# A change to a kernel

A Trainium2 kernel in raw Bass. Each change is traced through the code before it is run; then its result is given, and at the end why.

## The inputs

From the reference program:

~~~python
D_MODEL = 1024
BATCH = 1
SEQ = 2048
DEPTH = 1
DEC_BATCH = 8
DEC_SEQ = 8
PAST_LEN = 2048
PAGE_SIZE = 128
HEAD_DIM = 64
N_HEADS = D_MODEL // HEAD_DIM
N_HEADS_A = N_HEADS // 2
N_HEADS_B = N_HEADS - N_HEADS_A
D_A = N_HEADS_A * HEAD_DIM
D_B = N_HEADS_B * HEAD_DIM
N_IN = 3 * D_A + 3 * D_B + N_HEADS_A
_SPLITS = (D_A, 2 * D_A, 3 * D_A, 3 * D_A + D_B, 3 * D_A + 2 * D_B, 3 * D_A + 3 * D_B)
ROPE_DIM = HEAD_DIM // 4
ROPE_THETA = 500000.0
D_FF = 4 * D_MODEL
DILATED_PAIRS = ((128, 1), (512, 4), (2048, 16))
WIN_MAX = 2048
MAX_DIL = 16
Q_BLOCK = 128
RMS_EPS = 1e-6
NEG_INF = -1e30
FORGET_BIAS = 8.0
kernel_name = 'hybrid_fox_dilated_decoder_step'
_drawn_inputs = setup_inputs
def setup_inputs(seed: int = 0) -> dict:
    key = jax.random.key(seed)
    ks = jax.random.split(key, 20)
    n_pages = PAST_LEN // PAGE_SIZE
    n_used = DEC_BATCH * n_pages
    n_pool = n_used + n_used // 4
    wb = min(WIN_MAX, PAST_LEN)
    nrm = jax.random.normal
    f32 = jnp.float32
    return {
        'x_prompt': nrm(ks[0], (BATCH, SEQ, D_MODEL), f32),
        'x_sample': nrm(ks[1], (DEC_BATCH, DEC_SEQ, D_MODEL), f32),
        'cache_k': nrm(ks[2], (DEPTH, n_pool, PAGE_SIZE, N_HEADS_A, HEAD_DIM), f32),
        'cache_v': nrm(ks[3], (DEPTH, n_pool, PAGE_SIZE, N_HEADS_A, HEAD_DIM), f32),
        'cache_logf': jax.nn.log_sigmoid(FORGET_BIAS + 0.5 * nrm(ks[4], (DEPTH, n_pool, PAGE_SIZE, N_HEADS_A), f32)),
        'state_win_k': nrm(ks[5], (DEPTH, DEC_BATCH, wb, N_HEADS_B, HEAD_DIM), f32),
        'state_win_v': nrm(ks[6], (DEPTH, DEC_BATCH, wb, N_HEADS_B, HEAD_DIM), f32),
        'page_table': jax.random.permutation(ks[7], n_pool)[:n_used].reshape(DEC_BATCH, n_pages).astype(jnp.int32),
        'g_attn': 1.0 + 0.02 * nrm(ks[8], (DEPTH, D_MODEL), f32),
        'w_in': nrm(ks[9], (DEPTH, D_MODEL, N_IN), f32) * D_MODEL ** -0.5,
        'b_f': FORGET_BIAS + 0.1 * nrm(ks[10], (DEPTH, N_HEADS_A), f32),
        'g_qa': 1.0 + 0.02 * nrm(ks[11], (DEPTH, HEAD_DIM), f32),
        'g_ka': 1.0 + 0.02 * nrm(ks[12], (DEPTH, HEAD_DIM), f32),
        'g_qb': 1.0 + 0.02 * nrm(ks[13], (DEPTH, HEAD_DIM), f32),
        'g_kb': 1.0 + 0.02 * nrm(ks[14], (DEPTH, HEAD_DIM), f32),
        'w_o': nrm(ks[15], (DEPTH, D_MODEL, D_MODEL), f32) * D_MODEL ** -0.5,
        'g_mlp': 1.0 + 0.02 * nrm(ks[16], (DEPTH, D_MODEL), f32),
        'w_up': nrm(ks[17], (DEPTH, D_MODEL, D_FF), f32) * D_MODEL ** -0.5,
        'w_down': nrm(ks[18], (DEPTH, D_FF, D_MODEL), f32) * D_FF ** -0.5,
    }
def setup_inputs(seed=0):
    import zlib
    import numpy as np
    out = dict(_drawn_inputs(seed))
    spreads = {}
    factors = {'cache_logf': 8.0,
     'g_attn': 2.923,
     'g_qa': 8.0,
     'g_ka': 3.126,
     'g_qb': 8.0,
     'g_kb': 2.927,
     'g_mlp': 3.181}
    for name, (base, spread) in spreads.items():
        noise = np.random.default_rng([zlib.crc32(name.encode()), seed]).standard_normal(out[name].shape)
        drawn = base * np.exp(spread * noise) if base else spread * noise
        out[name] = __import__('jax').numpy.asarray(drawn.astype(out[name].dtype))
    for name, factor in factors.items():
        out[name] = (out[name] * factor).astype(out[name].dtype)
    return out
~~~

## The kernel

This version passes the check below. Parts that the changes do not touch are left out, as marked.

~~~python
from contextlib import ExitStack
import numpy as np
import concourse.bass as bass
from concourse import mybir
F32 = mybir.dt.float32
F32R = mybir.dt.float32r
BF16 = mybir.dt.bfloat16
I32 = mybir.dt.int32
ALU = mybir.AluOpType
ACT = mybir.ActivationFunctionType
AX_X = mybir.AxisListType.X
ds = bass.ds
P = 128
D_MODEL = 1024
# ... lines 15 to 21 left out
D_G = HEADS * HD
# ... lines 23 to 25 left out
N_TILES = TILES + 1
ROWS = N_TILES * P
N_SAMPLE = DEC_BATCH * DEC_SEQ
N_FA = HEADS
# ... lines 30 to 32 left out
class Phase:
# ... lines 34 to 47 left out
    def sem(self, name):
        self.held.append(self.nc.alloc_semaphore(f"{self.name}_{name}"))
# ... lines 50 to 70 left out
PASS_COLS = 2 * D_G
W_COLS = PASS_COLS + N_FA
def project(nc, c, dram):
    w_in = dram["w_in"]
    pieces = [[(0, 2 * D_G, D_G), (D_G, 5 * D_G, D_G + N_FA)],
              [(0, 0, PASS_COLS)],
              [(0, 3 * D_G, PASS_COLS)]]
    dests = [(dram["v_a"], dram["v_b"]), (dram["q_a"], dram["k_a"]), (dram["q_b"], dram["k_b"])]
    PAIRS = TILES // 2
    width = [W_COLS, PASS_COLS, PASS_COLS]
    with Phase(nc, "proj") as ph:
        w_in_slot = ph.sb("w_raw", [P, 2, W_COLS])
        w_hi = ph.sb("w_hi", [P, 2, KC * W_COLS], F32R)
        w_lo = ph.sb("w_lo", [P, 2, KC * W_COLS], F32R)
        x_in = ph.sb("x_in", [P, 2, D_MODEL])
        xg = ph.sb("xg", [P, D_MODEL])
        x_hi = ph.sb("x_hi", [P, 2, D_MODEL], F32R)
        x_lo = ph.sb("x_lo", [P, 2, D_MODEL], F32R)
        z = ph.sb("z", [P, 2, PASS_COLS])
        sq = ph.sb("sq", [P, W_COLS])
        junk = ph.sb("junk", [P, W_COLS])
        zt_more = ph.sb("zt", [P, 2, PASS_COLS])
        zt_hi = [junk[:, 0:PASS_COLS], zt_more[:, 0, :]]
        zt_lo = [xg[:, :], zt_more[:, 1, :]]
        w_raw = [w_in_slot[:, 0, :], w_in_slot[:, 1, :], sq[:, :], junk[:, :]]
        W_SLOTS = len(w_raw)
        gains = ph.sb("gains", [P, 2, 2, HD])
        g_attn = ph.sb("g_attn", [P, KC])
        b_f = ph.sb("b_f", [P, N_FA])
        rope = ph.sb("rope", [P, 2, N_TILES, 16])
        turn = ph.sb("turn", [P, 2, 16, 16])
        sums = ph.sb("sums", [P, N_TILES])
        mean = ph.sb("mean", [P, N_TILES])
        rstd = ph.sb("rstd", [P, N_TILES])
        head_sum = ph.sb("head_sum", [P, 16])
        head_mean = ph.sb("head_mean", [P, 16])
        head_rstd = ph.sb("head_rstd", [P, 16])
        minus_half = ph.sb("minus_half", [P, 16])
        fa = ph.sb("fa", [P, N_TILES * N_FA])
        lf_t = ph.sb("lf_t", [P, 5, N_TILES * N_FA])
        t_ps = [ph.ps(f"t{j}", [P, D_MODEL]) for j in range(2)]
        z_ps = [ph.ps(f"z{j}", [P, PASS_COLS]) for j in range(2)]
        consts = ph.sem("consts")
        pool_set = ph.sem("pool_set")
        w_loaded = ph.sems("w_loaded", 4)
        w_hi_done = ph.sem("w_hi_done")
        w_split = ph.sem("w_split")
        x_loaded = ph.sems("x_loaded")
        x_turned = ph.sem("x_turned")
        squared = ph.sem("squared")
        mean_done = ph.sem("mean_done")
        rstd_done = ph.sem("rstd_done")
        xg_done = ph.sem("xg_done")
        hi_done = ph.sem("hi_done")
        lo_done = ph.sem("lo_done")
        xt_kept = ph.sems("xt_kept")
        xt_loaded = ph.sems("xt_loaded")
        product = ph.sem("product")
        z_out = ph.sem("z_out")
        fa_out = ph.sem("fa_out")
        sq_z = ph.sem("sq_z")
        hsum = ph.sem("hsum")
        hmean = ph.sem("hmean")
        hrstd = ph.sem("hrstd")
        z_normed = ph.sem("z_normed")
        z_gained = ph.sem("z_gained")
        turned = ph.sem("turned")
        z_final = ph.sem("z_final")
        z_sent = ph.sems("z_sent")
        zt_turned = ph.sem("zt_turned")
        zt_hi_done = ph.sem("zt_hi_done")
        zt_lo_done = ph.sem("zt_lo_done")
        zt_sent = ph.sems("zt_sent")
        lf = ph.sem("lf")
        lf_exp = ph.sem("lf_exp")
        lf_sent = ph.sem("lf_sent")
        before_done = ph.sem("before_done")
        c_summed = ph.sem("c_summed")
        c_out = ph.sem("c_out")
# ... lines 150 to 155 stand in the diff
        def xt_use(p, i, j):
            return (N_TILES * (p - 1) + j) // 2 + i
        def zt_at(p, i, j):
            r = TILES * (p - 1) + 2 * i + j
            return r, r % 2, r // 2
        def w_slot(p, k):
            return k % W_SLOTS if p == 0 else 0
        def w_arrived(eng, p, k):
            if p == 0:
                eng.wait_ge(w_loaded[k % W_SLOTS], 16 * 2 * (k // W_SLOTS + 1))
            else:
                eng.wait_ge(w_loaded[0], 16 * (2 * KC // W_SLOTS + KC * (p - 1) + 1 + k))
        def w_part(w, p, k):
            return w[:, p % 2, ds(k * W_COLS, width[p])]
        @block.sync
        def _(sp):
            def load_w(p, k):
                for d0, s0, n in pieces[p]:
                    sp.dma_start(w_raw[w_slot(p, k)][:, d0:d0 + n], w_in[ds(k * P, P), s0:s0 + n])\
                        .then_inc(w_loaded[w_slot(p, k)], 16)
            def load_x(t, i, j):
                n, slot, _use = at(0, i, j)
                sp.wait_ge(x_turned, n + 1)
                sp.wait_ge(squared, n + 1)
                sp.dma_start(x_in[:, slot, :], dram["x"][ds(t * P, P), :]).then_inc(x_loaded[slot], 16)
            def keep_xt(i, j):
                n, slot, _use = at(0, i, j)
                sp.wait_ge(hi_done, n + 1)
                sp.wait_ge(lo_done, n + 2)
                rows = ds((2 * i + j) * P, P)
                sp.dma_start(dram["xt"][0, rows, :], x_hi[:, slot, :].bitcast(F32)).then_inc(xt_kept[slot], 16)
                sp.dma_start(dram["xt"][1, rows, :], x_lo[:, slot, :].bitcast(F32)).then_inc(xt_kept[slot], 16)
            def load_xt(p, i, j):
                n, slot, _use = at(p, i, j)
                sp.wait_ge(product, n + 1)
                rows = ds((2 * i + j) * P, P)
                sp.dma_start(x_hi[:, slot, :].bitcast(F32), dram["xt"][0, rows, :]).then_inc(xt_loaded[slot], 16)
                sp.dma_start(x_lo[:, slot, :].bitcast(F32), dram["xt"][1, rows, :]).then_inc(xt_loaded[slot], 16)
            def store_z(p, i, j):
                n, slot, _use = at(p, i, j)
                if p == 0:
                    sp.wait_ge(z_out, 4 + 2 * (n + 1))
                else:
                    sp.wait_ge(z_final, n - N_TILES + 1)
                for q in range(2):
                    sp.dma_start(dests[p][q][ds((2 * i + j) * P, P), :],
                                 z[:, slot, q * D_G:(q + 1) * D_G]).then_inc(z_sent[slot], 16)
            def store_zt(p, i, j):
                r, slot, _use = zt_at(p, i, j)
                sp.wait_ge(zt_lo_done, r + 3)
                cols = ds((2 * i + j) * P, P)
                for half, tile in ((0, zt_hi), (1, zt_lo)):
                    sp.dma_start(dram["zt"][half, p - 1, :, cols].rearrange("(b p) t -> p b t", p=P),
                                 tile[slot].rearrange("p (b t) -> p b t", t=P)).then_inc(zt_sent[slot], 16)
            sp.sem_inc(x_turned, 2)
            sp.sem_inc(squared, 2)
            for slot in range(2):
                sp.sem_inc(z_sent[slot], 32)
                sp.sem_inc(zt_sent[slot], 32)
            load_x(0, 0, 0)
            load_x(1, 0, 1)
            for k in range(W_SLOTS):
                load_w(0, k)
            sp.dma_start(g_attn[:, :], dram["g_attn"]).then_inc(consts, 16)
            sp.dma_start(b_f[:, :], dram["b_f"].partition_broadcast(P)).then_inc(consts, 16)
            for n, name in enumerate(("g_qa", "g_ka", "g_qb", "g_kb")):
                sp.dma_start(gains[:, n // 2, n % 2, :],
                             dram[name].partition_broadcast(P)).then_inc(consts, 16)
            for n, name in enumerate(("rope_cos", "rope_sin")):
                sp.dma_start(rope[:, n, :, :],
# ... lines 226 to 244 left out
            sp.wait_ge(xt_kept[1], 32 * PAIRS)
            load_xt(1, 0, 0)
            store_z(0, PAIRS - 1, 1)
            load_xt(1, 0, 1)
            store_z(0, PAIRS, 0)
            sp.wait_ge(lf, LF_STEPS)
            sp.dma_start(dram["logf"].rearrange("(t p) h -> p t h", p=P),
                         c["logf"][:, :].rearrange("p (t h) -> p t h", h=HEADS)).then_inc(lf_sent, 16)
            for p in (1, 2):
                for j in range(2):
                    if p == 2 and j == 0:
                        store_zt(1, PAIRS - 1, 1)
                    load_xt(p, 0, j + 2)
                    store_z(p, 0, j)
                if p == 1:
                    sp.wait_ge(w_split, KC * 2)
                    load_w(2, 0)
                    sp.wait_ge(c_out, 2)
                    sp.dma_start(dram["negc"].rearrange("h (a n) -> h a n", a=2), x_in[0:HEADS, :, :])\
                        .then_inc(c_sent, 16)
                for i in range(1, PAIRS - 1):
                    for j in range(2):
                        store_zt(p, i, j - 2)
                        load_xt(p, i, j + 2)
                        store_z(p, i, j)
                    if p == 1:
                        sp.wait_ge(w_split, KC * 2 + i)
                        load_w(2, i)
                store_zt(p, PAIRS - 1, -2)
                load_xt(p, PAIRS, 0)
                store_z(p, PAIRS - 1, 0)
                if p == 1:
                    sp.wait_ge(w_split, KC * 2 + PAIRS - 1)
                    load_w(2, PAIRS - 1)
                store_zt(p, PAIRS - 1, -1)
                if p == 1:
                    load_xt(2, 0, 0)
                store_z(p, PAIRS - 1, 1)
                store_zt(p, PAIRS - 1, 0)
                if p == 1:
                    load_xt(2, 0, 1)
                store_z(p, PAIRS, 0)
            store_zt(2, PAIRS - 1, 1)
            uses = 3 * N_TILES
            sp.wait_ge(z_sent[0], 32 + 32 * ((uses + 1) // 2))
            sp.wait_ge(z_sent[1], 32 + 32 * (uses // 2))
            for slot in range(2):
                sp.wait_ge(zt_sent[slot], 32 + 32 * TILES)
            sp.wait_ge(lf_sent, 16)
            sp.wait_ge(c_sent, 16)
        @block.scalar
        def _(act):
            def hi_w(p, k):
                w_arrived(act, p, k)
                act.activation(w_part(w_hi, p, k), w_raw[w_slot(p, k)][:, 0:width[p]],
                               ACT.Copy).then_inc(w_hi_done, 1)
            def hi_x(i, j):
                n, slot, use = at(0, i, j)
                act.wait_ge(x_loaded[slot], 16 * (use + 1))
                act.wait_ge(squared, n + 2)
                act.activation(junk[:, 0:D_MODEL], x_in[:, slot, :], ACT.Square,
                               accum_out=sums[:, ds(2 * i + j, 1)]).then_inc(squared, 1)
                act.wait_ge(xg_done, 2 * (n + 1))
                act.wait_ge(product, n + 1)
                if use > 0:
                    act.wait_ge(xt_kept[slot], 32 * use)
                act.activation(x_hi[:, slot, :], xg[:, :], ACT.Copy).then_inc(hi_done, 1)
            def scale(p, i, j):
                n, slot, use = at(p, i, j)
                if p == 0:
# ... lines 315 to 323 stand in the diff
                    for q in range(2):
                        act.activation(sq[:, q * D_G:(q + 1) * D_G], z[:, slot, q * D_G:(q + 1) * D_G],
                                       ACT.Square).then_inc(sq_z, 1)
            def hi_zt(p, i, j):
                r, slot, use = zt_at(p, i, j)
                act.wait_ge(zt_turned, r + 1)
                act.wait_ge(zt_sent[slot], 32 * (use + 1))
                act.activation(zt_hi[slot].bitcast(F32R), t_ps[slot][:, :], ACT.Copy).then_inc(zt_hi_done, 1)
            act.sem_inc(z_out, 4)
            for k in range(KC):
                hi_w(0, k)
            act.wait_ge(w_split, KC)
            hi_x(0, 0)
            hi_x(0, 1)
            scale(0, 0, 0)
            hi_x(0, 2)
# ... lines 340 to 347 stand in the diff
            scale(0, PAIRS, 0)
            act.wait_ge(lf, 2)
            act.activation(lf_t[:, 1, :], lf_t[:, 0, :], ACT.Exp).then_inc(lf_exp, 1)
            for p in (1, 2):
                if p == 2:
                    hi_zt(1, PAIRS - 1, 1)
                scale(p, 0, 0)
                scale(p, 0, 1)
                if p == 1:
                    hi_w(2, 0)
                for i in range(1, PAIRS):
                    hi_zt(p, i, -2)
                    scale(p, i, 0)
                    hi_zt(p, i, -1)
                    scale(p, i, 1)
                    if p == 1:
                        hi_w(2, i)
                hi_zt(p, PAIRS, -2)
                scale(p, PAIRS, 0)
            hi_zt(2, PAIRS - 1, 1)
        @block.gpsimd
        def _(pool):
            pool.sem_inc(lo_done, 1)
            pool.memset(minus_half[:, :], -0.5).then_inc(pool_set, 1)
            pool.wait_ge(consts, 16 * 8)
            for g in range(2):
                pool.tensor_scalar(gains[:, g, 0, :], gains[:, g, 0, :], HD ** -0.5, None,
                                   ALU.mult).then_inc(pool_set, 1)
            pool.wait_ge(pool_set, 3)
            def lo_x(i, j):
                n, slot, _use = at(0, i, j)
                pool.wait_ge(mean_done, n + 1)
                pool.tensor_tensor(rstd[:, ds(2 * i + j, 1)], mean[:, ds(2 * i + j, 1)],
                                   minus_half[:, 0:1], ALU.pow).then_inc(rstd_done, 1)
                pool.wait_ge(hi_done, n + 1)
                pool.tensor_tensor(x_lo[:, slot, :], xg[:, :], x_hi[:, slot, :].bitcast(F32),
                                   ALU.subtract).then_inc(lo_done, 1)
            def norm(p, i, j):
                n, slot, _use = at(p, i, j)
                m = n - N_TILES
                zs = z[:, slot, :]
                pool.wait_ge(z_out, 4 + 2 * (n + 1))
                pool.wait_ge(hmean, m + 1)
                pool.tensor_tensor(head_rstd[:, :], head_mean[:, :], minus_half[:, :],
                                   ALU.pow).then_inc(hrstd, 1)
                pool.wait_ge(z_normed, m + 1)
                for q in range(2):
                    part = zs[:, q * D_G:(q + 1) * D_G].rearrange("p (h d) -> p h d", d=HD)
                    last = q == 1 and p == 1
                    op = pool.tensor_tensor(part, part, gains[:, p - 1, q:q + 1, :].to_broadcast([P, HEADS, HD]),
                                            ALU.mult)
                    op.then_inc(z_final if last else z_gained, 1)
                if p == 1:
                    return
                b = m - N_TILES
                pool.wait_ge(z_gained, N_TILES + 2 * (b + 1))
                zh = zs.rearrange("p (h d) -> p h d", d=HD)
                def table(a, d0, d1):
                    return rope[:, a, ds(2 * i + j, 1), d0:d1].to_broadcast([P, 16, d1 - d0])
                pool.tensor_tensor(turn[:, 0, :, :], zh[:, :, 0:16], table(0, 0, 16), ALU.mult).then_inc(turned, 1)
                pool.tensor_tensor(turn[:, 1, :, 0:8], zh[:, :, 8:16], table(1, 0, 8), ALU.mult).then_inc(turned, 1)
                pool.tensor_tensor(turn[:, 1, :, 8:16], zh[:, :, 0:8], table(1, 8, 16), ALU.mult)\
                    .then_inc(turned, 1)
                pool.wait_ge(turned, 3 * (b + 1))
                pool.tensor_tensor(zh[:, :, 0:16], turn[:, 0, :, :], turn[:, 1, :, :], ALU.add)\
                    .then_inc(z_final, 1)
            for i in range(0, PAIRS):
                for j in range(2):
                    lo_x(i, j)
            lo_x(PAIRS, 0)
            for p in (1, 2):
                for i in range(0, PAIRS):
                    for j in range(2):
                        norm(p, i, j)
                norm(p, PAIRS, 0)
        @block.vector
        def _(dve):
            def lo_w(p, k):
                dve.wait_ge(w_hi_done, KC * p + k + 1)
                dve.tensor_tensor(w_part(w_lo, p, k), w_raw[w_slot(p, k)][:, 0:width[p]],
                                  w_part(w_hi, p, k).bitcast(F32), ALU.subtract).then_inc(w_split, 1)
            def gain_x(i, j):
                n, slot, _use = at(0, i, j)
                dve.wait_ge(x_turned, n + 3)
                dve.wait_ge(lo_done, n + 1)
                for q in range(2):
                    dve.tensor_tensor(xg[:, q * 512:(q + 1) * 512].rearrange("p (k m) -> p k m", m=P),
                                      t_ps[slot][:, q * 512:(q + 1) * 512].rearrange("p (k m) -> p k m", m=P),
                                      g_attn[:, 4 * q:4 * q + 4].unsqueeze(2).to_broadcast([P, 4, P]),
                                      ALU.mult).then_inc(xg_done, 1)
            def mean_x(i, j):
                n, _slot, _use = at(0, i, j)
                dve.wait_ge(squared, n + 3)
                dve.tensor_scalar(mean[:, ds(2 * i + j, 1)], sums[:, ds(2 * i + j, 1)], 1.0 / D_MODEL, EPS,
                                  ALU.mult, ALU.add).then_inc(mean_done, 1)
            def forget(i, j):
# ... lines 444 to 450 stand in the diff
                n, slot, _use = at(p, i, j)
                m = n - N_TILES
                dve.wait_ge(sq_z, 2 * (m + 1))
                dve.tensor_reduce(head_sum[:, :], sq[:, 0:PASS_COLS].rearrange("p (h d) -> p h d", d=HD),
                                  AX_X, ALU.add).then_inc(hsum, 1)
                dve.wait_ge(hsum, m + 2)
                dve.tensor_scalar(head_mean[:, :], head_sum[:, :], 1.0 / HD, EPS, ALU.mult, ALU.add)\
                    .then_inc(hmean, 1)
                dve.wait_ge(hrstd, m + 1)
                zh = z[:, slot, :].rearrange("p (h d) -> p h d", d=HD)
                dve.tensor_tensor(zh, zh, head_rstd[:, :].unsqueeze(2).to_broadcast([P, 16, HD]), ALU.mult)\
                    .then_inc(z_normed, 1)
            def lo_zt(p, i, j):
                r, slot, _use = zt_at(p, i, j)
                dve.wait_ge(zt_hi_done, r + 1)
                dve.tensor_tensor(zt_lo[slot].bitcast(F32R), t_ps[slot][:, :], zt_hi[slot],
                                  ALU.subtract).then_inc(zt_lo_done, 1)
            dve.sem_inc(fa_out, 2)
            dve.sem_inc(hsum, 1)
            dve.sem_inc(zt_lo_done, 2)
            for k in range(KC):
                lo_w(0, k)
            dve.wait_ge(consts, 16 * 8)
            for j in range(2):
                gain_x(0, j)
                mean_x(0, j)
            for i in range(0, PAIRS - 1):
                for j in range(2):
                    forget(i, j)
                    gain_x(i, j + 2)
                    mean_x(i, j + 2)
                lo_w(1, i)
            forget(PAIRS - 1, 0)
            gain_x(PAIRS, 0)
            mean_x(PAIRS, 0)
            forget(PAIRS - 1, 1)
            lo_w(1, PAIRS - 1)
            forget(PAIRS, 0)
            step = [0]
            def chain(op):
                op.then_inc(lf, 1)
                step[0] += 1
                dve.wait_ge(lf, step[0])
            t = [lf_t[:, a, :] for a in range(5)]
            dve.wait_ge(fa_out, 2 + N_TILES)
            chain(dve.tensor_scalar(t[2], fa[:, :], -1.0, None, ALU.mult))
            chain(dve.tensor_tensor(t[0], fa[:, :], t[2], ALU.min))
            dve.wait_ge(lf_exp, 1)
            chain(dve.tensor_scalar(t[2], t[1], 2.0, None, ALU.add))
            chain(dve.reciprocal(t[3], t[2]))
            chain(dve.tensor_tensor(t[2], t[1], t[3], ALU.mult))
            chain(dve.tensor_tensor(t[3], t[2], t[2], ALU.mult))
            chain(dve.tensor_scalar(t[4], t[3], 2.0 / 15, None, ALU.mult))
            for k in (13, 11, 9, 7, 5, 3):
                chain(dve.scalar_tensor_tensor(t[4], t[4], 2.0 / k, t[3], ALU.add, ALU.mult))
            chain(dve.scalar_tensor_tensor(t[4], t[4], 2.0, t[2], ALU.add, ALU.mult))
            chain(dve.scalar_tensor_tensor(c["logf"][:, :], fa[:, :], 0.0, t[4], ALU.min, ALU.subtract))
            assert step[0] == LF_STEPS
            before, logf = c["before"], c["logf"]
            dve.memset(before[:, 0:HEADS], 0.0).then_inc(before_done, 1)
            for t in range(1, TILES):
                dve.wait_ge(before_done, t)
                dve.tensor_tensor(before[:, t * HEADS:(t + 1) * HEADS], before[:, (t - 1) * HEADS:t * HEADS],
                                  logf[:, (t - 1) * HEADS:t * HEADS], ALU.add).then_inc(before_done, 1)
            for p in (1, 2):
                if p == 2:
                    lo_zt(1, PAIRS - 1, 1)
                heads(p, 0, 0)
                heads(p, 0, 1)
                if p == 1:
                    dve.wait_ge(c_summed, 1)
                    for j in range(2):
                        dve.tensor_scalar(x_in[0:HEADS, j, :], t_ps[j][0:HEADS, :], -1.0, None,
                                          ALU.mult).then_inc(c_out, 1)
                    lo_w(2, 0)
                for i in range(1, PAIRS):
                    lo_zt(p, i, -2)
                    heads(p, i, 0)
                    lo_zt(p, i, -1)
                    heads(p, i, 1)
                    if p == 1:
                        lo_w(2, i)
                lo_zt(p, PAIRS, -2)
                heads(p, PAIRS, 0)
            lo_zt(2, PAIRS - 1, 1)
        @block.tensor
        def _(pe):
            def turn_x(i, j):
# ... lines 539 to 544 stand in the diff
                mm.then_inc(x_turned, 1)
            def products(p, i, j, first=False, between=None):
                n, slot, _use = at(p, i, j)
                if p == 0:
                    pe.wait_ge(hi_done, n + 1)
                    pe.wait_ge(lo_done, n + 2)
# ... lines 551 to 562 stand in the diff
                    for out, w0, cols in parts:
                        ws = slice(k * W_COLS + w0, k * W_COLS + w0 + cols)
                        pe.matmul(out, x_hi[:, slot, xs], w_hi[:, p % 2, ws], start=(k == 0), stop=False)
                        pe.matmul(out, x_hi[:, slot, xs], w_lo[:, p % 2, ws], start=False, stop=False)
                        mm = pe.matmul(out, x_lo[:, slot, xs], w_hi[:, p % 2, ws], start=False,
                                       stop=(k == KC - 1))
                mm.then_inc(product, 1)
            def turn_z(p, i, j):
                n, zslot, _use = at(p, i, j)
                r, slot, _u = zt_at(p, i, j)
                pe.wait_ge(z_final, n - N_TILES + 1)
                pe.wait_ge(zt_lo_done, r + 1)
                for k in range(KC):
                    mm = pe.transpose(t_ps[slot][:, k * P:(k + 1) * P], z[:, zslot, k * P:(k + 1) * P],
                                      c["ident"][:, :])
                mm.then_inc(zt_turned, 1)
            def sum_logf():
                pe.wait_ge(fa_out, 2 + N_TILES)
                pe.wait_ge(before_done, TILES)
                for t in range(TILES):
                    out = t_ps[t // 8][0:HEADS, t % 8 * P:(t % 8 + 1) * P]
                    hs = slice(t * HEADS, (t + 1) * HEADS)
                    pe.matmul(out, c["logf"][:, hs], c["upto"][:, :], start=True, stop=False)
                    mm = pe.matmul(out, c["before"][:, hs], c["ones"][:, :], start=False, stop=True)
                mm.then_inc(c_summed, 1)
            pe.sem_inc(product, 2)
            turn_x(0, 0)
            products(0, 0, 0, first=True, between=lambda: turn_x(0, 1))
            products(0, 0, 1, between=lambda: turn_x(0, 2))
            for i in range(1, PAIRS):
                products(0, i, 0, between=lambda: turn_x(i, 1))
                products(0, i, 1, between=lambda: turn_x(i, 2))
            products(0, PAIRS, 0)
            for p in (1, 2):
                pe.wait_ge(w_split, KC * (p + 1))
                products(p, 0, 0, between=(lambda: turn_z(1, PAIRS - 1, 1)) if p == 2 else None)
                products(p, 0, 1)
                if p == 1:
                    sum_logf()
                    pe.wait_ge(c_out, 2)
                for i in range(1, PAIRS):
                    for j in range(2):
                        products(p, i, j, between=lambda: turn_z(p, i, j - 2))
                products(p, PAIRS, 0, between=lambda: turn_z(p, PAIRS, -2))
            turn_z(2, PAIRS - 1, 1)
PT_BANKS = 3
PT_SLOTS = 4
O_SLOTS = 4
MAX_SLOTS = 8
S_COLS = 2048
HEAD_GROUPS = 2 * TILES // 4
class Count:
    def __init__(self, sem, n):
        self.sem, self.n = sem, n
    def start(self, eng):
        eng.sem_inc(self.sem, 2 * self.n)
    def wait(self, eng, h, k):
        eng.wait_ge(self.sem, self.n * h + 2 * self.n + k + 1)
def last_user(used, k):
    for back in range(1, len(used) + 1):
        if used[(k - back) % len(used)] & used[k]:
            return k - back
    raise ValueError("nothing used it")
def forgetting_steps():
    steps = []
    for i in range(TILES):
        w = (i + 1) * P
        steps.append([dict(q0=i * P, d=1, k0=0, w=w, p=(i % 2) * S_COLS, v=list(range(i + 1)), o=i)])
    return steps
def dilated_units():
    units, base = [], 0
    for d in (1, 4, 16):
        nb = SEQ // d // P
        for r in range(d):
            for n in range(nb):
                at = base + r * nb + n
                q0 = n * P * d + r
                if n:
                    units.append(dict(q0=q0, d=d, k0=q0 - P * d, w=2 * P, v=[at - 1, at], o=at))
                else:
                    units.append(dict(q0=q0, d=d, k0=q0, w=P, v=[at], o=at))
# ... lines 644 to 655 left out
def attend(nc, c, dram, dilated):
# ... lines 657 to 662 left out
    for s, step in enumerate(steps):
        width = sum(u["w"] for u in step)
        first_piece.append(len(pieces))
# ... lines 666 to 668 left out
    first_piece.append(NQ)
    groups = []
    first_group, last_group = [], []
    for s, step in enumerate(steps):
        blocks = [(u, b) for u in range(len(step)) for b in range(step[u]["w"] // P)]
        first_group.append(len(groups))
        groups += [(s, blocks[k:k + 4]) for k in range(0, len(blocks), 4)]
        last_group.append(len(groups) - 1)
# ... lines 677 to 691 left out
    with Phase(nc, "dil" if dilated else "fox") as ph:
# ... lines 693 to 704 left out
        t_ps = [ph.ps(f"t{k}", [P, 4 * P]) for k in range(PT_BANKS)]
# ... lines 706 to 727 left out
            before = ph.sb("before", [P, TILES * HEADS])
# ... lines 729 to 736 left out
        def branch_views(tile, hh, cols):
            out = []
            for b, d in enumerate((1, 4, 16) if dilated else (1,)):
                nb = SEQ // d // P
                for r in range(1 if d in (1, 16) else d):
                    t0 = b * TILES + r * nb
                    n = nb if d != 16 else d
                    out.append((tile[:, hh, t0:t0 + n, 0:cols], b, d, r))
# ... lines 745 to 816 left out
        def copy_group(eng, i, hh, b):
            h = 2 * i + hh
            turned.wait(eng, h, b)
            bank = t_ps[b % PT_BANKS]
# ... lines 821 to 829 left out
            if copier[b] == 0:
                op = nc.scalar.activation(to, bank[:, 0:n], ACT.Copy)
# ... lines 832 to 951 left out
        def _(pe):
# ... lines 953 to 959 left out
            def turn_head(i, hh):
# ... lines 961 to 964 left out
                for b in range(HEAD_GROUPS):
                    bank_free(h, b)
                    src = q_in if b < HEAD_GROUPS // 2 else k_in
                    for k in range(4):
                        mm = pe.transpose(t_ps[b % PT_BANKS][:, k * P:(k + 1) * P],
# ... lines 970 to 984 left out
            def turn_group(i, hh, g):
# ... lines 986 to 990 left out
                for k, (u, blk) in enumerate(blocks):
                    p0 = steps[s][u]["p"] + blk * P
                    mm = pe.transpose(t_ps[b % PT_BANKS][:, k * P:(k + 1) * P], p_sb[:, p0:p0 + P], c["ident"][:, :])
# ... lines 994 to 1045 left out
def fox_plan():
    plan = [dict(low=[], turn=[], back=[]) for _ in range(NT_FOX)]
    def spread(pieces, first, last, ahead):
        for n, q in enumerate(pieces):
            plan[first + n * (last + 1 - first) // len(pieces)]["low"].append((ahead, q))
# ... lines 1051 to 1053 left out
    plan[35]["turn"].append((1, 0))
    plan[1]["turn"].append((0, 1))
    plan[9]["turn"].append((0, 2))
    plan[21]["turn"].append((0, 3))
    plan[1]["back"].append((-1, MACROS - 1))
    for m in range(MACROS - 1):
        plan[FOX_BASE[m + 1] + 1]["back"].append((0, m))
    return plan
def attend_fox(nc, c, dram):
# ... lines 1063 to 1066 left out
    with Phase(nc, "fox") as ph:
# ... lines 1068 to 1136 left out
        def _(sp):
            def load(h):
                hh = h % 2
                q_rows, k_rows = slice(h * HD, (h + 1) * HD), slice(D_G + h * HD, D_G + (h + 1) * HD)
# ... lines 1141 to 1205 left out
        def _(act):
            def out_copy(h, m):
# ... lines 1208 to 1210 left out
                act.activation(oT[:, n % 2, :], o_ps[n % 2][0:HD + 1, :], ACT.Copy).then_inc(o_out.sem, 1)
# ... lines 1212 to 1374 left out
def sample_attend(nc, c, dram, dilated):
# ... lines 1376 to 1388 left out
    with Phase(nc, "sdil" if dilated else "sfox") as ph:
        k_in = ph.sb("k_in", [P, 2, NT, D_G])
        v_in = ph.sb("v_in", [P, 2, NT, D_G])
# ... lines 1392 to 1395 left out
        new_in = ph.sb("new_in", [2 * DEC_SEQ, 2, D_G])
        v_new = ph.sb("v_new", [DEC_SEQ, 2, D_G])
# ... lines 1398 to 1406 left out
        t_ps = [ph.ps(f"t{k}", [P, 4 * P]) for k in range(2)]
        m_ps = ph.ps("m", [P, 512])
        o_ps = ph.ps("o", [P, D_G])
# ... lines 1410 to 1420 left out
            after = ph.sb("after", [P, P])
# ... lines 1422 to 1527 left out
        def copy_tile(eng, i, x):
# ... lines 1529 to 1534 left out
            src = t_ps[x % 2][:, :].rearrange("p (j m) -> p j m", m=P)
            if copier[x] == 0:
                nc.scalar.activation(to, src, ACT.Copy).then_inc(copied[0].sem, 1)
# ... lines 1538 to 1540 left out
        def _(act):
# ... lines 1542 to 1545 left out
            with act.Fori(0, PAIRS) as i:
# ... lines 1547 to 1554 left out
                for g in range(PG + 1):
                    p_turned.wait(act, i, g)
                    pv.wait(act, i, g - 2 if g >= 2 else g - PG - 1)
                    if g < PG:
                        n = len(p_groups[g]) * P
                        op = act.activation(pT[:, g % 2, 0:n], t_ps[g % 2][:, 0:n], ACT.Copy)
                    else:
                        op = act.activation(pT_new[:, :], t_ps[g % 2][0:DEC_SEQ, 0:P], ACT.Copy)
                    op.then_inc(p_copied.sem, 1)
                out.wait(act, i, 3)
                for s2 in range(2):
                    rows = ds(i * 2 * DEC_SEQ + SEQ + s2 * DEC_SEQ, DEC_SEQ)
                    col = D_G if dilated else 0
                    act.dma_start(dram["att"][rows, col:col + D_G].rearrange("q (h d) -> h q d", h=HEADS),
# ... lines 1569 to 1571 left out
        def _(dve):
# ... lines 1573 to 1576 left out
            if not dilated:
                for k in range(2):
                    dve.wait_ge(lf_turned, k + 1)
                    dve.tensor_copy(lf_in[:, 4 * k:4 * k + 4, :, :],
                                    t_ps[k][:, :].rearrange("p (h b t) -> p h b t", h=4, b=DEC_BATCH))\
# ... lines 1582 to 1649 left out
        def _(pe):
# ... lines 1651 to 1654 left out
            if not dilated:
                pe.wait_ge(lf_loaded, 16)
                for k in range(2):
                    for h in range(4):
                        mm = pe.transpose(t_ps[k][:, h * P:(h + 1) * P], lf_pages[:, :, 4 * k + h], c["ident"][:, :])
# ... lines 1660 to 1663 left out
            def turn_tile(i, x):
# ... lines 1665 to 1672 left out
                for j in range(4):
                    mm = pe.transpose(t_ps[x % 2][:, j * P:(j + 1) * P], k_in[:, s2, t, j * P:(j + 1) * P],
# ... lines 1675 to 1689 left out
            with pe.Fori(0, PAIRS) as i:
# ... lines 1691 to 1726 left out
                def turn_p(g):
# ... lines 1728 to 1733 left out
                    if g < PG:
                        for k, t in enumerate(p_groups[g]):
                            mm = pe.transpose(t_ps[g % 2][:, k * P:(k + 1) * P], p_sb[:, t * P:(t + 1) * P],
                                              c["ident"][:, :])
                    else:
                        mm = pe.transpose(t_ps[g % 2][0:DEC_SEQ, 0:P], p_sb[:, W:W + DEC_SEQ], c["ident"][:, :])
# ... lines 1740 to 1761 left out
def join_heads(nc, c, dram, g, first, tiles, h_hi, h_lo, x1):
    with Phase(nc, f"join{g}") as ph:
# ... lines 1764 to 1766 left out
        parts = ph.sb("parts", [P, 3, HEADS, HD + 2])
# ... lines 1768 to 1771 left out
        w_raw = [(h, hg)[k // 2][:, k % 2 * D_G:(k % 2 + 1) * D_G] for k in range(4)]
# ... lines 1773 to 1824 left out
        def _(sp):
            def load_o(t, slot):
# ... lines 1827 to 1834 left out
                sp.dma_start(o_in[:, slot, 0:D_G], dram["att"][rows, 0:D_G]).then_inc(o_loaded[slot], 16)
                if not (isinstance(t, int) and t == 0):
                    sp.wait_ge(merged, 2 * t)
                sp.dma_start(parts[:, :, :, :].rearrange("p b h d -> p b (h d)"),
                             dram["dil"][:, rows, :].rearrange("b p n -> p b n")).then_inc(parts_loaded, 16)
            def load_w(k):
                sp.dma_start(w_raw[k % 4], dram["w_o"][k // 2 * P:(k // 2 + 1) * P,
                                                             k % 2 * D_G:(k % 2 + 1) * D_G])\
# ... lines 1843 to 1861 left out
        def _(act):
# ... lines 1863 to 1865 left out
            def hi_o(t):
                act.wait_ge(o_turned, t + 1)
                for q in range(2):
                    if not (isinstance(t, int) and t == 0):
                        act.wait_ge(product, 2 * t + q - 1)
                    half = slice(q * D_G, (q + 1) * D_G)
                    act.activation(o_hi[:, half], to_ps[:, half], ACT.Copy).then_inc(o_hi_done, 1)
            def hi_h(t):
                act.wait_ge(hg_done, 2 * (t + 1))
                act.activation(h_hi[:, :, ds(t * P, P)] if not isinstance(t, int) or t < n_prompt else
# ... lines 1876 to 1878 left out
                               ACT.Copy).then_inc(h_hi_done, 1)
            def body(t, odd=None):
# ... lines 1881 to 1891 left out
                act.activation(h[:, :], x1[:, ds(t, 1), :].rearrange("p a n -> p (a n)"), ACT.Copy,
                               scale=stat[:, 2:3]).then_inc(h_done, 1)
# ... lines 1894 to 1896 left out
            for k in range(2 * KC):
# ... lines 1898 to 1900 left out
                act.activation(w_hi[:, k // 2, k % 2 * D_G:(k % 2 + 1) * D_G], w_raw[k % 4], ACT.Copy).then_inc(w_hi_done, 1)
# ... lines 1902 to 1905 left out
        def _(pool):
            pool.memset(minus_half[:, :], -0.5).then_inc(half_set, 1)
            pool.wait_ge(half_set, 1)
            def weigh(t):
                pool.wait_ge(weights, 7 * (t + 1))
                pool.tensor_tensor(parts[:, :, :, 0:HD], parts[:, :, :, 0:HD],
# ... lines 1912 to 1930 left out
        def _(dve):
            m = parts[:, :, :, HD + 1]
            l = parts[:, :, :, HD]
# ... lines 1934 to 1949 left out
            def branch_sum(t, slot, uses):
                dve.wait_ge(weighed, t + 1)
                dve.wait_ge(o_loaded[slot], 16 * uses)
                out = o_in[:, slot, D_G:D_MODEL].rearrange("p (h d) -> p h d", d=HD)
                dve.tensor_tensor(out, parts[:, 0, :, 0:HD], parts[:, 1, :, 0:HD], ALU.add).then_inc(merged, 1)
                dve.wait_ge(merged, 2 * t + 1)
                dve.tensor_tensor(out, out, parts[:, 2, :, 0:HD], ALU.add).then_inc(merged, 1)
            def lo_o(t):
                for q in range(2):
                    dve.wait_ge(o_hi_done, 2 * t + q + 1)
                    half = slice(q * D_G, (q + 1) * D_G)
# ... lines 1961 to 1971 left out
            def body(t, odd=None, uses=None):
# ... lines 1973 to 1980 left out
                for q in range(2):
                    part = x1[:, ds(t, 1), q * D_G:(q + 1) * D_G].rearrange("p a n -> p (a n)")
                    dve.tensor_tensor(part, pr_ps[slot][:, q * D_G:(q + 1) * D_G], part, ALU.add).then_inc(added, 1)
# ... lines 1984 to 1991 left out
            for k in range(2 * KC):
# ... lines 1993 to 1996 left out
                half = slice(k % 2 * D_G, (k % 2 + 1) * D_G)
# ... lines 1998 to 2012 left out
        def _(pe):
# ... lines 2014 to 2031 left out
            def body(t, odd=None):
                has, prompt = ahead(t)
                slot = t % 2 if isinstance(t, int) else odd
                for half in range(2):
# ... lines 2036 to 2040 left out
                    for k in range(half * KC // 2, (half + 1) * KC // 2):
                        a = slice(k * P, (k + 1) * P)
                        for q in range(2):
                            b = slice(q * D_G, (q + 1) * D_G)
# ... lines 2045 to 2056 left out
def mlp(nc, c, dram, g, first, tiles, h_hi, h_lo, x1):
# ... lines 2058 to 2065 left out
    with Phase(nc, f"mlp{g}") as ph:
# ... lines 2067 to 2123 left out
        def _(act):
            def hi_w(b, par):
                for q in range(PIECES):
                    act.wait_ge(w_loaded[q % 2], 16 * (2 * b + q // 2 + 1))
                    act.activation(w_hi[:, par, q, :], w_raw[:, q % 2, :], ACT.Copy).then_inc(w_hi_done, 1)
            def relu(s, par, ch):
# ... lines 2130 to 2137 left out
                act.activation(u_hi[:, u_slot(par, ch), :, 0:n], u[:, :, 0:n], ACT.Copy).then_inc(u_hi_done, 1)
            def body(b, par, more):
                for ch in range(NCH):
                    if ch == 0 and more:
                        act.wait_ge(y_done, tiles_before(b))
                        hi_w(b + 1, 1 - par)
# ... lines 2144 to 2158 left out
            hi_w(0, 0)
            relu(0, 0, 0)
            cur[0] = 0
            def first_body():
                hi_w(1, 1)
# ... lines 2164 to 2189 left out
        def _(dve):
# ... lines 2191 to 2201 left out
            def body(b, par, more):
                for ch, (t0, nt, _c0, n) in enumerate(chunks):
                    if ch == 0 and more:
                        lo_w(b + 1, 1 - par)
                    for m in range(nt):
# ... lines 2207 to 2212 left out
                        for q in range(2):
                            part = x1[0:rows, t, q * D_G:(q + 1) * D_G]
                            dve.tensor_tensor(part, y_ps[(tiles * par + t) % 2][0:rows, q * D_G:(q + 1) * D_G], part,
# ... lines 2216 to 2220 left out
        def _(pe):
# ... lines 2222 to 2235 left out
            def down(b, par, ch, first_tiles):
# ... lines 2237 to 2239 left out
                for m in range(nt):
# ... lines 2241 to 2245 left out
                    for q in range(2):
                        out = out_ps[0:rows, q * D_G:(q + 1) * D_G]
                        b_ = slice(q * D_G, (q + 1) * D_G)
# ... lines 2249 to 2330 left out
def layout(inputs):
    a = {k: np.asarray(v) for k, v in inputs.items()}
    out = {
# ... lines 2334 to 2337 left out
        "cache_k": a["cache_k"][0].reshape(-1, PAGE, D_G),
        "cache_v": a["cache_v"][0].reshape(-1, PAGE, D_G),
        "cache_logf": a["cache_logf"][0],
        "win_k": a["state_win_k"][0].reshape(DEC_BATCH, PAST, D_G),
        "win_v": a["state_win_v"][0].reshape(DEC_BATCH, PAST, D_G),
# ... lines 2343 to 2348 left out
OUTS = {
    "y": (ROWS, D_MODEL),
    "k_a": (ROWS, D_G), "v_a": (ROWS, D_G), "logf": (ROWS, HEADS), "k_b": (ROWS, D_G), "v_b": (ROWS, D_G),
    "new_win_k": (DEC_BATCH, PAST, D_G), "new_win_v": (DEC_BATCH, PAST, D_G),
}
SCRATCH = {"xt": (2, ROWS, D_MODEL), "zt": (2, 2, PASS_COLS, SEQ), "negc": (HEADS, SEQ),
           "q_a": (ROWS, D_G), "q_b": (ROWS, D_G), "att": (ROWS, D_MODEL),
# ... lines 2356 to 2382 left out
~~~

## The check

Each version is built for the chip and then run in the instruction-level simulator with its race detector on. The run must end, and the outputs must be finite and agree with the reference within bounds. A version can fail by a data race, a semaphore race, a deadlock, NaN or inf, wrong values, a read of memory that it has not written, or a refusal by the build. The simulator fills memory that was never written with NaN and refuses most reads of bytes that still belong to an earlier tile.

## Change 1, to the kernel above

~~~diff
--- before.py
+++ after.py
@@ -150,6 +150,7 @@
         c_sent = ph.sem("c_sent")
         block = ph.block()
         LF_STEPS = 15
+        THIRD = W_COLS // 3
         def at(p, i, j):
             n = N_TILES * p + 2 * i + j
             return n, n % 2, n // 2
@@ -315,9 +316,18 @@
                     act.wait_ge(rstd_done, n + 1)
                 act.wait_ge(product, n + 3)
                 act.wait_ge(z_sent[slot], 32 * (use + 1))
-                for q in range(2):
-                    act.activation(z[:, slot, q * D_G:(q + 1) * D_G], z_ps[slot][:, q * D_G:(q + 1) * D_G],
-                                   ACT.Copy, scale=rstd[:, ds(2 * i + j, 1)]).then_inc(z_out, 1)
+                by = rstd[:, ds(2 * i + j, 1)]
+                if p == 0:
+                    both = z_ps[slot][:, :].rearrange("p (b n) -> p b n", b=2)[:, :, 0:THIRD]
+                    act.activation(z[:, slot, 0:2 * THIRD].rearrange("p (b n) -> p b n", b=2), both,
+                                   ACT.Copy, scale=by).then_inc(z_out, 1)
+                    act.wait_ge(fa_out, n + 3)
+                    act.activation(z[:, slot, 2 * THIRD:PASS_COLS], t_ps[slot][:, 0:PASS_COLS - 2 * THIRD],
+                                   ACT.Copy, scale=by).then_inc(z_out, 1)
+                else:
+                    for q in range(2):
+                        act.activation(z[:, slot, q * D_G:(q + 1) * D_G], z_ps[slot][:, q * D_G:(q + 1) * D_G],
+                                       ACT.Copy, scale=by).then_inc(z_out, 1)
                 if p > 0:
                     act.wait_ge(z_out, 4 + 2 * (n + 1))
                     act.wait_ge(hsum, n - N_TILES + 1)
@@ -340,8 +350,8 @@
             scale(0, 0, 1)
             for i in range(0, PAIRS - 1):
                 hi_x(i, 3)
+                hi_w(1, i)
                 scale(0, i, 2)
-                hi_w(1, i)
                 hi_x(i, 4)
                 scale(0, i, 3)
             hi_w(1, PAIRS - 1)
@@ -444,7 +454,7 @@
                 n, slot, _use = at(0, i, j)
                 dve.wait_ge(rstd_done, n + 1)
                 dve.wait_ge(product, n + 3)
-                dve.scalar_tensor_tensor(fa[:, ds((2 * i + j) * N_FA, N_FA)], t_ps[slot][:, 0:N_FA],
+                dve.scalar_tensor_tensor(fa[:, ds((2 * i + j) * N_FA, N_FA)], t_ps[slot][:, THIRD - N_FA:THIRD],
                                          rstd[:, ds(2 * i + j, 1)], b_f[:, :], ALU.mult, ALU.add)\
                     .then_inc(fa_out, 1)
             def heads(p, i, j):
@@ -539,6 +549,7 @@
                 n, slot, use = at(0, i, j)
                 pe.wait_ge(x_loaded[slot], 16 * (use + 1))
                 pe.wait_ge(fa_out, n + 1)
+                pe.wait_ge(z_out, 2 * (n + 1))
                 for k in range(KC):
                     mm = pe.transpose(t_ps[slot][:, k * P:(k + 1) * P], x_in[:, slot, k * P:(k + 1) * P],
                                       c["ident"][:, :])
@@ -551,12 +562,14 @@
                 else:
                     pe.wait_ge(xt_loaded[slot], 32 * (xt_use(p, i, j) + 1))
                 pe.wait_ge(z_out, 2 * (n + 1))
-                parts = [(z_ps[slot][:, q * D_G:(q + 1) * D_G], q * D_G, D_G) for q in range(2)]
                 if p == 0:
-                    parts.append((t_ps[slot][:, 0:N_FA], PASS_COLS, N_FA))
+                    parts = [(z_ps[slot][:, 0:THIRD], 0, THIRD), (z_ps[slot][:, D_G:D_G + THIRD], THIRD, THIRD),
+                             (t_ps[slot][:, 0:THIRD], 2 * THIRD, THIRD)]
+                else:
+                    parts = [(z_ps[slot][:, q * D_G:(q + 1) * D_G], q * D_G, D_G) for q in range(2)]
                 for k in range(KC):
                     xs = slice(k * P, (k + 1) * P)
-                    if k == 2 and between:
+                    if k == 3 and between:
                         between()
                     if first:
                         pe.wait_ge(w_split, KC * p + k + 1)
~~~

### Trace

1. The hunks, in order.
- H1 adds `THIRD = W_COLS // 3`.
- H2 (`scale`, p == 0) reads 344 columns from each bank of `z_ps[slot]` into `z`, waits on `fa_out`, then reads `t_ps[slot]` into the rest of `z`. It still makes two `z_out` increments.
- H3 moves `hi_w(1, i)` ahead of `scale(0, i, 2)` on ScalarE. It touches `w_loaded[0]`, `w_hi_done`, `w_hi[:, 1]`.
- H4 (`forget`) reads `t_ps[slot][:, THIRD - N_FA:THIRD]`.
- H5 (`turn_x`) adds a wait on `z_out`.
- H6 (`products`) uses three parts of width THIRD for p == 0, and `between` moves from k == 2 to k == 3.

2. Constants. Some of their definitions are left out; the shapes give D_G = 512, N_FA = 8, KC = 8, TILES = 16, N_TILES = 17, PAIRS = 8. So PASS_COLS = 1024, W_COLS = 1032, THIRD = 344, and 3 × 344 = 1032 with no remainder. No tile is added or enlarged.

3. Columns. Do the three parts reach the right places?
- Weights 0:344 go to `z_ps[:, 0:344]`, 344:688 to `z_ps[:, 512:856]`, 688:1032 to `t_ps[:, 0:344]`.
- `both` is [P, 2, 344] with block step 512: columns 0:344 and 512:856. The destination `z[:, slot, 0:688]` is [P, 2, 344] with step 344, so z columns 0:688 match weight columns 0:688.
- `t_ps[:, 0:336]` goes to `z[:, slot, 688:1024]`, 336 wide on both sides.
- `pieces[0]` puts the forget weights at 512 + 512 = 1024:1032, which is 336:344 of part three. `forget` reads `THIRD - N_FA:THIRD` = 336:344.
Columns 344:512 and 856:1024 of `z_ps` are not written in pass 0 and neither new read names them.

4. Legality. Each PSUM tile is 4096 bytes per partition, two banks. A part is 1376 bytes, starting at byte 0 or 2048, so each matmul output lies in one bank. The three accumulation groups use three different banks, each with `start=(k == 0)`. The transposes of `between` go to the other slot's `t_ps`, so no open group loses its bits, at k == 2 or k == 3. The Trainium skill, "Advanced Engine Details and Errata", states that trn2 can read several PSUM banks in one instruction, and the step of 512 elements stays inside the 1024-element row. On width limits special to float32r matmuls the Trainium skill does not say; 344 is even, below 512, and the weight offsets are element-aligned.

5. ScalarE against VectorE on bank 0 of `t_ps[slot]`. The Trainium skill, "PSUM — Partial Sum Buffer", warns that two engines reading one bank at once collide. `dve.sem_inc(fa_out, 2)` starts the count, and forget(n) raises it to n + 3 on completion. ScalarE waits `fa_out >= n + 3`: 3 for n = 0, 11 for n = 8, 19 for n = 16. Its read follows forget(n). The first activation, before that wait, reads only `z_ps`. Both reads follow `act.wait_ge(product, n + 3)`, the end of products(n).

6. The next writer of `t_ps[slot]` is turn_x(n + 2). `z_out` starts at 4 and is 4 + 2(m + 1) after scale(m). turn_x(n) waits for 2(n + 1):
- n = 0, 1: 2 and 4, met by the start value, with no earlier reader.
- n = 2: 6 = scale(0) complete. n = 9: 20 = scale(7). n = 16: 34 = scale(14).
The ScalarE queue is strict FIFO and the even value needs both increments. gain_x(n) follows through `x_turned >= n + 3`, so it cannot share the bank with scale(n − 2). products(n) writes part three after `hi_done >= n + 1`, which follows `xg_done`, so gain_x(n) has read the transposes.

7. The end of pass 0. scale(15) reads `t_ps[1]` and scale(16) reads `t_ps[0]`. `sum_logf` then writes both tiles and waits only on `fa_out` and `before_done`. Can it overwrite what scale(16) is still reading? It is issued after `products(1, 0, 1)`, n = 18, which holds `pe.wait_ge(z_out, 2 * (n + 1))` = 38 = 4 + 2 × 17. That is scale(16) complete. The `turn_z` transposes come later on the same queue. The hazard is closed by that wait.

8. Deadlock from the new `fa_out` wait. The queues in pass 0:
- ScalarE: hi_x0, hi_x1, scale0, hi_x2, scale1, hi_x3, hi_w(1,0), scale2, hi_x4, scale3, hi_x5, hi_w(1,1), scale4, and so on.
- VectorE: gain0, mean0, gain1, mean1, forget0, gain2, mean2, forget1, gain3, mean3, lo_w(1,0), forget2, gain4, mean4, forget3, and so on.
scale0 needs forget0, behind gain1 (turn1 at `z_out` 4, lo_x0) and mean1 (the square in hi_x1): all available. scale1 needs forget1, behind gain2 and mean2. gain2 needs turn2, inside products(1), which needs scale0 and forget0, both done. mean2 needs the square in hi_x2, ahead of scale1. scale2 needs forget2, behind lo_w(1,0), which waits `w_hi_done >= 9` from hi_w(1,0). H3 places that ahead of scale2, so no cycle forms.

9. Middle and last trips. scale8 (i = 3) follows hi_x9 and hi_w(1,3); forget8 follows mean9 and lo_w(1,3). scale14 follows hi_w(1,6); forget14 follows lo_w(1,6). hi_x16 needs gain16, hence turn16, hence scale14, which is ahead of it. forget15 follows mean16 and precedes lo_w(1,7). forget16 follows lo_w(1,7), and `hi_w(1, PAIRS - 1)` precedes `scale(0, PAIRS, 0)`. Every dependency points backward in these queues.

10. The moved `hi_w(1, i)`. It waits `w_loaded[0] >= 16 * (5 + i)`, reads `w_raw[0]` and writes `w_hi[:, 1]`. Its neighbours touch `x_hi`, `xg`, `junk` and `z`, none of those bytes. The order of `w_hi_done` increments is unchanged. It now needs load_w(1, i) before scale(2i + 2). The sync-queue lines that issue load_w(1, i) are left out, so whether store_z of tile 2i + 2 stands ahead of it cannot be read.

11. `between` at k == 3. In the first product the PE passes `w_split` 1 to 3 before turn1; those come from hi_w(0, k) and lo_w(0, k), which wait on no PE work. In passes 1 and 2 turn_z keeps its own waits, and `product` still rises after it. `z_out` gains two per tile in every pass, so store_z and `norm` keep valid thresholds.

12. Weighing. No printed line gives a race, a cycle, an unwritten read or a wrong column. The riskiest new access is ScalarE's read of `t_ps[slot][:, 0:336]`. It is closed before by `act.wait_ge(fa_out, n + 3)` and after by `pe.wait_ge(z_out, 2 * (n + 1))`, in `turn_x` and, for `sum_logf`, in `products`. What stays open is the position of load_w(1, i) in the omitted lines and any builder rule on the 344-wide matmul. The forecast is that the version passes.

Verdict before the run: it passes the check (chance of passing: 85 in 100).

### Result

The version passed the check. It also gave the right result on a Trainium2 chip.

## Why change 1 passed

A near version failed with a data race:

~~~text
PsumBankConflict: PSUM bank conflict (core 0): Activation READ(proj_t0) and the earlier DVE READ(proj_t0) both use PSUM bank 0, partitions 0-31, and nothing orders them: the earlier instruction is DVE instruction #16 and engine Activation is only synchronized with DVE instructions through #14.
[cut]
~~~

From that version to this one:

~~~diff
--- before.py
+++ after.py
@@ -322,4 +322,5 @@
                     act.activation(z[:, slot, 0:2 * THIRD].rearrange("p (b n) -> p b n", b=2), both,
                                    ACT.Copy, scale=by).then_inc(z_out, 1)
+                    act.wait_ge(fa_out, n + 3)
                     act.activation(z[:, slot, 2 * THIRD:PASS_COLS], t_ps[slot][:, 0:PASS_COLS - 2 * THIRD],
                                    ACT.Copy, scale=by).then_inc(z_out, 1)
@@ -350,6 +351,6 @@
             for i in range(0, PAIRS - 1):
                 hi_x(i, 3)
+                hi_w(1, i)
                 scale(0, i, 2)
-                hi_w(1, i)
                 hi_x(i, 4)
                 scale(0, i, 3)
~~~

The weak point is bank 0 of `t_ps[slot]` in pass 0. Before the change only `forget` on VectorE read the product there. Now `scale` on ScalarE reads columns 0:336 while `forget` reads 336:344, and both are released by the wait on `product` at `n + 3`.

The deciding rule is in the Trainium skill, "PSUM — Partial Sum Buffer": two engines on one bank and quadrant collide, even read against read at disjoint columns. The message agrees.

`act.wait_ge(fa_out, n + 3)` orders the two reads. `fa_out` starts at 2 and forget(n) raises it to n + 3. The near version lacks that wait, and its message names Activation and DVE reads of `proj_t0`, bank 0.

The pair is likely scale(0) and forget(0). ScalarE's wait on `xg_done` for tile 1 covers the second `gain_x` operation; `mean_x` and `forget` follow it, which fits #14 and #16.

The wait needs the moved `hi_w(1, i)`. forget(2) stands behind `lo_w(1, 0)`, which waits for `w_hi_done` to reach 9, set by `hi_w(1, 0)`. Left after scale(2), it would close a cycle (not run).

`pe.wait_ge(z_out, 2 * (n + 1))` in `turn_x` keeps the next transposes off the bank: 6 for tile 2 means scale(0) is complete.

The trace in hindsight. The forecast was right. Step 5 decided it: it named the read-against-read bank hazard and the `fa_out` wait, the line the near version lacks. Steps 6 and 7 closed the overwrite, and step 8 closed the cycle. 

Three steps rested on unseen material:
- Step 2 inferred constants from shapes.
- Step 10 depended on the left-out lines that issue `load_w(1, i)`.
- Step 4 left the 344-wide float32r matmul open.

The run ended, so those loads form no cycle. The build accepted the width, and the chip run gave the right result with it.

To carry over. When a change makes a second engine read a PSUM tile, check by bank, not by column, that a semaphore orders the two readers and holds off the next TensorE write. Then follow the new wait through both queues to confirm its producer is not queued behind work that the waiting engine issues later.
